# A change to a kernel

A Trainium2 kernel in Tile. Each change is traced through the code before it is run; then its result is given, and at the end why.

## The inputs

From the reference program:

~~~python
D_MODEL = 2048
BATCH = 1
SEQ = 256
DEPTH = 1
CHUNK = 64
PLE_DIM = 256
MIX_WIDTH = D_MODEL
SSM_WIDTH = MIX_WIDTH // 2
SSM_GROUP = 16
SSM_GROUPS = SSM_WIDTH // SSM_GROUP
SSM_STATE = 64
SB_WIDTH = MIX_WIDTH - SSM_WIDTH
SB_HEAD_DIM = 128
SB_HEADS = SB_WIDTH // SB_HEAD_DIM
Q_BLOCK = 128
D_FF = ((8 * D_MODEL // 3 + 255) // 256) * 256
EPS = 1e-6
DT_MIN = 1e-3
DT_MAX = 1e-1
LAMBDA_RE_MAX = -1e-4
kernel_name = "hybrid_s5_stickbreaking_macaron_layer"
_drawn_inputs = setup_inputs
def setup_inputs(seed: int = 0) -> dict:
    key = jax.random.key(seed)
    ks = iter(jax.random.split(key, 40))
    D, F = D_MODEL, D_FF
    G, H, P = SSM_GROUPS, SSM_GROUP, SSM_STATE
    def nrm(shape, scale):
        return scale * jax.random.normal(next(ks), shape, jnp.float32)
    def gain(n):
        return 1.0 + nrm((DEPTH, n), 0.02)
    n_idx = jnp.arange(P, dtype=jnp.float32)
    return {
        "x": nrm((BATCH, SEQ, D), 1.0),
        "p": nrm((DEPTH, BATCH, SEQ, PLE_DIM), 1.0),
        "ffn1_norm": gain(D),
        "ffn1_w_gate": nrm((DEPTH, D, F), D ** -0.5),
        "ffn1_w_up": nrm((DEPTH, D, F), D ** -0.5),
        "ffn1_w_down": nrm((DEPTH, F, D), F ** -0.5),
        "mix_norm": gain(D),
        "w_in": nrm((DEPTH, D, SSM_WIDTH + 3 * SB_WIDTH), D ** -0.5),
        "ssm_lambda_re": -0.5 + nrm((DEPTH, G, P), 0.01),
        "ssm_lambda_im": math.pi * jnp.broadcast_to(n_idx, (DEPTH, G, P)) + nrm((DEPTH, G, P), 0.01),
        "ssm_b_re": nrm((DEPTH, G, P, H), (2 * H) ** -0.5),
        "ssm_b_im": nrm((DEPTH, G, P, H), (2 * H) ** -0.5),
        "ssm_c_re": nrm((DEPTH, G, H, P), (2 * P) ** -0.5),
        "ssm_c_im": nrm((DEPTH, G, H, P), (2 * P) ** -0.5),
        "ssm_log_dt": jax.random.uniform(next(ks), (DEPTH, G), jnp.float32, math.log(DT_MIN), math.log(DT_MAX)),
        "ssm_d": nrm((DEPTH, SSM_WIDTH), 1.0),
        "ssm_w_glu": nrm((DEPTH, SSM_WIDTH, SSM_WIDTH), SSM_WIDTH ** -0.5),
        "ssm_b_glu": nrm((DEPTH, SSM_WIDTH), 0.01),
        "q_norm": gain(SB_HEAD_DIM),
        "k_norm": gain(SB_HEAD_DIM),
        "out_norm_ssm": gain(SSM_WIDTH),
        "out_norm_sb": gain(SB_WIDTH),
        "w_out": nrm((DEPTH, MIX_WIDTH, D), MIX_WIDTH ** -0.5),
        "ffn2_norm": gain(D),
        "ffn2_w_gate": nrm((DEPTH, D, F), D ** -0.5),
        "ffn2_w_up": nrm((DEPTH, D, F), D ** -0.5),
        "ffn2_w_down": nrm((DEPTH, F, D), F ** -0.5),
        "ple_norm": gain(D),
        "w_ple_gate": nrm((DEPTH, D, D), D ** -0.5),
        "w_ple_proj": nrm((DEPTH, PLE_DIM, D), PLE_DIM ** -0.5),
        "ple_post_norm": gain(D),
    }
def setup_inputs(seed=0):
    import zlib
    import numpy as np
    out = dict(_drawn_inputs(seed))
    spreads = {}
    factors = {'ffn1_norm': 7.188,
     'mix_norm': 4.053,
     'ssm_lambda_re': 200.0,
     'ssm_b_re': 3.282,
     'ssm_b_im': 3.354,
     'ssm_c_re': 3.289,
     'ssm_c_im': 3.296,
     'ssm_b_glu': 64.0,
     'q_norm': 8.0,
     'k_norm': 8.0,
     'out_norm_ssm': 58.72,
     'out_norm_sb': 51.536,
     'ffn2_norm': 24.95,
     'ple_norm': 64.0,
     'ple_post_norm': 200.0}
    for name, (base, spread) in spreads.items():
        noise = np.random.default_rng([zlib.crc32(name.encode()), seed]).standard_normal(out[name].shape)
        drawn = base * np.exp(spread * noise) if base else spread * noise
        out[name] = jnp.asarray(drawn.astype(out[name].dtype))
    for name, factor in factors.items():
        out[name] = (out[name] * factor).astype(out[name].dtype)
    return out
~~~

## The kernel

This version passes the check below. Parts that the changes do not touch are left out, as marked.

~~~python
import math
from contextlib import ExitStack, contextmanager
import concourse.bass as bass
import concourse.tile as tile
from concourse import mybir
from concourse._compat import with_exitstack
from concourse.masks import make_identity
F32 = mybir.dt.float32
F32R = mybir.dt.float32r
I32 = mybir.dt.int32
AF = mybir.ActivationFunctionType
ALU = mybir.AluOpType
AX = mybir.AxisListType
# ... lines 14 to 23 left out
NB = 512
# ... lines 25 to 28 left out
def layer_kernel(ctx: ExitStack, tc: tile.TileContext, a: dict, shapes: dict, out: bass.AP):
    nc = tc.nc
    _, T, D = shapes["x"]
# ... lines 32 to 38 left out
    TT = T // P
    ND = D // NB
    KD = D // P
    NF = F // NB
    NR = NG // 2
    NC = T // SL
    assert TT == 2 and NP == 64 and HC == 16 and DH == P and NC == 64 and SW == NH * DH
    cpool = ctx.enter_context(tc.tile_pool(name="const", bufs=1))
    smp = ctx.enter_context(tc.tile_pool(name="small", bufs=9))
    wp = ctx.enter_context(tc.tile_pool(name="wts", bufs=4))
    actp = ctx.enter_context(tc.tile_pool(name="act", bufs=1))
    comp = ctx.enter_context(tc.tile_pool(name="com", bufs=1))
# ... lines 51 to 57 left out
    def get(pool, tag, width=1024, bufs=1):
        return pool.tile([P, width], F32, tag=tag, name=uid(tag), bufs=bufs)
    def com(tag):
        return get(comp, tag, *{"sg": (1024, 1), "h": (1024, 2), "sq": (NB, 1), "mid": (2048, 1)}[tag])
# ... lines 62 to 67 left out
    def small(n=8):
        return smp.tile([P, 8], F32, tag="sm", name=uid("sm"))[:, :n]
# ... lines 70 to 78 left out
    def step():
        for g in list(beside):
            if next(g, beside) is beside:
# ... lines 82 to 85 left out
    def put_off(steps, fn, *args):
        def g():
            for _ in range(steps):
                yield
            fn(*args)
        return start(g())
    def pin(ins):
        return tc.keep_in_program_order(ins)
# ... lines 94 to 98 left out
    def make_masks():
        u = com("h")[:, :P]
# ... lines 101 to 106 left out
    def place_x():
        for t in range(TT):
            x = wp.tile([P, ND, NB], F32, tag="raw", name=uid("x"), bufs=5)
            xt[t][:] = [x[:, n, :] for n in range(ND)]
    def fetch_x(rows):
        place_x()
        for n in range(ND):
# ... lines 114 to 116 left out
    scr_x = dramp.tile([T, D], F32, name="scr_x")
# ... lines 118 to 120 left out
    def load_turned(n):
        turned = com("h" if n != 2 else "sg")
# ... lines 123 to 126 left out
    widths = [KD] * 4 + [NH] * 4 + [1] * 2
# ... lines 128 to 133 left out
    def split(hi, lo, src, scale=None, pinned=False):
        if scale is None:
# ... lines 136 to 142 left out
    def split_each(hi, lo, src, scales):
        for j, scale in enumerate(scales):
            nc.scalar.activation(hi[:, j], src[:, j], AF.Copy, scale=scale)
        for j, scale in enumerate(scales):
# ... lines 147 to 150 left out
    def rsqrt_mean(ss, n, width):
        ms = small(width)
        nc.vector.tensor_scalar(ms, ss, 1.0 / n, EPS, op0=ALU.mult, op1=ALU.add)
        r = small(width)
        nc.scalar.activation(r, ms, AF.Sqrt)
        nc.vector.reciprocal(r, r)
        t = small(width)
        nc.vector.tensor_tensor(out=t, in0=r, in1=r, op=ALU.mult)
        nc.vector.tensor_tensor(out=t, in0=t, in1=ms, op=ALU.mult)
        nc.vector.tensor_scalar(t, t, -0.5, 1.5, op0=ALU.mult, op1=ALU.add)
        nc.vector.tensor_tensor(out=r, in0=r, in1=t, op=ALU.mult)
        return r
# ... lines 163 to 184 left out
        ps = aux()
        for _ in range(n):
            pin(nc.tensor.matmul(ps[:, :P], lhsT=ones, rhs=ones, start=True, stop=True))
    def first_quarters(w, xn):
        rest = com("h")
        raws = [wp.tile([P, 4, NB], F32, tag="raw", name=uid("raw"), bufs=5) for _ in range(2)]
# ... lines 191 to 198 left out
        part = halves("n")
        parts = [[wp.tile([P, 2, NB], F32R, tag=s, name=uid(s)) for s in ("whi", "wlo")] for _ in range(2)]
        for j in range(4):
            xj = rest[:, (j - 1) * T : j * T] if j else gains[:, NCOL:]
            xhi, xlo = (u[:, j, :] for u in part)
# ... lines 204 to 214 left out
        xn.parts[0] = part
# ... lines 216 to 218 left out
    def weight_pair():
# ... lines 220 to 222 left out
        return [
            pool.tile([P, 2, NB], F32R, tag=s, name=uid(s), bufs=3 if pool is extra else None) for s in tags
# ... lines 225 to 230 left out
    def weight_split(raw, nk, own=None):
        for h in range(nk // 2):
            if own:
                hi, lo = (own.tile([P, 2, NB], F32R, name=uid(s)) for s in ("whi", "wlo"))
# ... lines 235 to 238 left out
    def weight_halves(w, k0, nk, n0, own=None):
        raw = wp.tile([P, 4, NB], F32, tag="raw", name=uid("raw"), bufs=5)
        src = w[k0 * P : (k0 + nk) * P, n0 : n0 + NB].rearrange("(j p) n -> p j n", p=P)
        nc.sync.dma_start(raw[:, :nk, :], src)
        return weight_split(raw, nk, own)
    def gemm_half(ps, half, ts, start, stop, cols=slice(0, NB)):
        (ahi, alo), (h, hi, lo) = half
        for j in range(2):
            for t in ts:
                lh = ahi[:, 2 * h + j, t * P : (t + 1) * P]
                ll = alo[:, 2 * h + j, t * P : (t + 1) * P]
                nc.tensor.matmul(ps[t], lhsT=lh, rhs=hi[:, j, cols], start=start and j == 0, stop=False)
                nc.tensor.matmul(ps[t], lhsT=ll, rhs=hi[:, j, cols], start=False, stop=False)
        for j in range(2):
            for t in ts:
                lh = ahi[:, 2 * h + j, t * P : (t + 1) * P]
                nc.tensor.matmul(ps[t], lhsT=lh, rhs=lo[:, j, cols], start=False, stop=stop and j == 1)
    def gemm_block(act, w, n0, nkt, first=()):
        ps = [acc(), acc()]
        for k0 in range(0, nkt, 4):
            part = act(k0 // 4)
            quarter = first[k0 // 4] if k0 // 4 < len(first) else weight_halves(w, k0, min(4, nkt - k0), n0)
            for half in list(quarter):
                k = k0 + 2 * half[0]
                gemm_half(ps, (part, half), range(TT), k == 0, k + 2 == nkt)
                if first and half[0] == 0 and k0 + 4 < nkt:
                    act(k0 // 4 + 1)
                step()
        return ps
    def gemm_pair(act, ws, nkt):
        ps = [[acc(), acc()] for _ in ws]
        last = nkt // 4 - 1
        for ks in (range(last - 1), (last - 1,), (last,)):
            for (w, n0), banks in zip(ws, ps):
                for k in ks:
                    part = act(k)
                    for half in list(weight_halves(w, 4 * k, 4, n0)):
                        gemm_half(banks, (part, half), range(TT), k + half[0] == 0, k == last and half[0] == 1)
                        step()
                if last in ks:
                    yield banks
    def gemm_resident(act, w, n0, nkt, own, own_k, parts=1):
        halves = []
        for k0 in range(0, nkt, 4):
            part = act(k0 // 4)
            for half in weight_halves(w, k0, min(4, nkt - k0), n0, own=own if k0 < own_k else None):
                halves.append((part, half))
        for t in range(TT):
            n = parts if t == TT - 1 else 1
            for c in range(n):
                ps = acc()[:, : NB // n]
                for i, half in enumerate(halves):
                    gemm_half({t: ps}, half, (t,), i == 0, i == len(halves) - 1, slice(c * NB // n, (c + 1) * NB // n))
                yield ps
    class Normed:
        def __init__(self, gain, laid=None, kinds="nnnn", late=1):
            self.early = ND - late
# ... lines 296 to 300 left out
            self.ss = [small(ND) for _ in range(TT)]
            self.r = None
        def block(self, n):
            if self.laid:
                ps = self.laid(n)
            elif n < self.early:
                if n % 2 == 0 or self.mid is None:
                    self.mid = com("mid")
# ... lines 309 to 311 left out
                out = com("h")
                for t in range(TT):
                    turn_blocks(mid, xt[t][n], t, 0, 4)
                soon = n >= ND - 2
# ... lines 316 to 334 left out
        def squares(self, n):
            for t in range(TT):
                pin(nc.scalar.activation(com("sq"), xt[t][n], AF.Square, accum_out=self.ss[t][:, n : n + 1]))
            if n == ND - 1:
                s = small(TT)
                for t in range(TT):
                    nc.vector.tensor_reduce(out=s[:, t : t + 1], in_=self.ss[t], axis=AX.X, op=ALU.add)
                self.r = rsqrt_mean(s, D, TT)
# ... lines 343 to 348 left out
    def whole_rows(pool, parts, pinned=False):
        hi, lo = parts
        u = pool.tile([P, 2, NB], F32, tag="sum", name=uid("whole"), bufs=2)
        added = nc.vector.tensor_tensor(
            out=u.rearrange("p j n -> p (j n)"), in0=hi.bitcast(F32).rearrange("p j t -> p (j t)"),
            in1=lo.bitcast(F32).rearrange("p j t -> p (j t)"), op=ALU.add,
        )
        if pinned:
            pin(added)
        return u.rearrange("p j n -> p (j n)").rearrange("p (j x b) -> p j x b", j=4, b=32)
    def sum_forms(pool, u, kind="n"):
        sums = pool.tile([P, 2, NB], F32, tag="sum", name=uid("rows"), bufs=2)
        s = sums.rearrange("p j n -> p (j n)").rearrange("p (z j x b) -> p z j x b", z=4, j=2, b=32)
        (a11, a21), (a12, a22) = ([u[:, k : k + 2, 4 * t : 4 * t + 4] for t in range(TT)] for k in (0, 2))
        for z, (x, y, op) in enumerate((
            (a21, a22, ALU.subtract), (s[:, 0], a11, ALU.subtract),
            (a11, a21, ALU.subtract), (a12, s[:, 1], ALU.add),
        )):
            nc.vector.tensor_tensor(out=s[:, z], in0=x, in1=y, op=op)
        both = halves(kind)
        split(*both, sums.rearrange("p j n -> p (j n)").rearrange("p (z t) -> p z t", z=4))
        return both
    class Seven:
        def __init__(self, act, sums, ws, pool, turns):
            self.act, self.sums, self.ws, self.pool, self.turns = act, sums, ws, pool, turns
            self.banks = {}
            self.begun = set()
        def bank(self, z):
            if z not in self.banks:
                if z in (1, 2, 4, 5):
                    self.banks[z] = acc()
                else:
                    double = aux()
                    for i, zz in enumerate((6, 7) if z in (6, 7) else (3, 8)):
                        self.banks[zz] = double[:, i * NB : (i + 1) * NB]
                    self.banks[6.7 if z in (6, 7) else 3.8] = double
            return self.banks[z]
        def begin(self, z):
            fresh = z not in self.begun
            self.begun.add(z)
            return fresh
        def product(self, z, left, src, final):
            self.multiply(z, left, self.prepare(src), final)
        def prepare(self, src):
            hi, lo = weight_pair()
            self.last = split(hi, lo, src)
            return hi, lo
        def multiply(self, z, left, parts, final):
            hi, lo = parts
            ps = self.bank(z)
            begin = self.begin(z)
            lh, ll = left
            for j in range(2):
                nc.tensor.matmul(ps, lhsT=lh[j], rhs=hi[:, j], start=begin and j == 0, stop=False)
# ... lines 403 to 406 left out
            t = self.pool.tile([P, 2, NB], F32, tag="sum", name=uid("sum"), bufs=2)
            nc.vector.tensor_tensor(out=t, in0=x, in1=y, op=ALU.add)
            return t
        def load(self, kb):
            raws = []
            for w, n0 in self.ws:
                raw = wp.tile([P, 4, NB], F32, tag="raw", name=uid("raw"), bufs=5)
                nc.sync.dma_start(
                    raw, w[4 * kb * P : 4 * (kb + 1) * P, n0 : n0 + NB].rearrange("(j p) n -> p j n", p=P)
# ... lines 416 to 418 left out
        def lefts(self, kb):
            parts, sums = self.act(kb), self.sums(kb)
# ... lines 421 to 425 left out
        def single(self, kb, one, six, seven):
            b11, b21, b12, b22 = self.load(kb)
            whole, summed = self.lefts(kb)
            final = shared
# ... lines 430 to 437 left out
            nc.scalar.copy(one, self.bank(1))
            self.banks[6] = self.bank(1)
# ... lines 440 to 445 left out
            copied, rest = self.last
            with tc.issue_after(rest):
                added = nc.vector.tensor_tensor(out=six, in0=self.bank(6), in1=one, op=ALU.add)
            with tc.issue_after(copied), tc.issue_after(added.ins):
                parts = self.prepare(b12)
            self.banks[7] = self.bank(1)
            self.multiply(7, summed(2), parts, final)
            put_off(0, nc.vector.tensor_tensor, seven, self.bank(7), six, ALU.add)
            step()
        def chunk(self, kb, final=()):
            if ring[0] is None:
                ring[:] = [self.turns, 0]
            b11, b21, b12, b22 = self.load(kb)
            whole, summed = self.lefts(kb)
            t1 = self.add(b11, b12)
            nc.gpsimd.dma_start(b12, b22, accum_op=ALU.add)
            self.product(1, whole(0, 0), b11, final)
            self.product(5, summed(0), t1, final)
            step()
            t2 = self.add(t1, b22)
            self.product(6, summed(1), t2, final)
            t4 = self.add(t2, b21)
            self.product(4, whole(1, 1), t4, final)
            step()
            self.product(2, whole(1, 0), b21, final)
            self.product(3, summed(3), b22, final)
            copied, rest = self.last
            step()
            with tc.issue_after(copied), tc.issue_after(rest):
                self.product(7, summed(2), b12, final)
            step()
        def column(self, side, kbs, final=False):
            zs = ((2, 4), (3, 8))[side]
            w, n0 = self.ws[side]
            for kb in kbs:
                part = self.act(kb)
                for half in list(weight_halves(w, 4 * kb, 4, n0)):
                    end = final and kb == kbs[-1] and half[0] == 1
                    for t in range(TT):
                        ps = self.bank(zs[t])
                        gemm_half({t: ps}, (part, half), (t,), self.begin(zs[t]), end)
                    step()
    shared = (1, 5, 6, 7)
    def ffn(i, xn, nxt, bg=None):
        wg, wu, wd = (a[f"ffn{i}_w_{s}"][0] for s in ("gate", "up", "down"))
# ... lines 491 to 494 left out
        sevens = pools.enter_context(sums_phase(f"sums{i}"))
# ... lines 496 to 498 left out
        turns = sevens
        sums = []
        mids = {}
        def turned(hp, f, hh):
            pair, n_pair = f // 2, min(2, NF - f // 2 * 2) * 4
            if f % 2 == 0:
                mids[pair] = com("mid")[:, : 128 * TT * n_pair].rearrange(
                    "p (q t f b) -> p q t f b", q=4, t=TT, b=32
                )
            for t in range(TT):
                turn_blocks(mids[pair], hh[:, t * NB : (t + 1) * NB], t, f % 2 * 4, 4)
            if f % 2 or f == NF - 1:
                hf = get(hp, f"hT{pair}", T * n_pair)
                turn_quarters(hf, mids[pair], 8)
                hT.append(by_tile(hf, n_pair))
        for f in range(NF):
            for kb, (at, steps) in enumerate(((2, 8), (5, 11))):
                if bg and f == at:
                    put_off(steps, lambda kb: sums.append(sum_forms(sevens, whole_rows(sevens, xn(kb), pinned=True), "h")), kb)
# ... lines 518 to 523 left out
            if f >= early or f in alone:
                sg, hh = com("sg"), com("h")
                gate_cols, up_cols = ([u[:, t * NB : (t + 1) * NB] for t in range(TT)] for u in (sg, hh))
                def opened(s, g=gate_cols, u=up_cols):
                    nc.scalar.copy(g[0], s.bank(1))
                    nc.vector.tensor_tensor(out=u[0], in0=s.bank(6), in1=g[0], op=ALU.add)
                    nc.vector.tensor_tensor(out=u[1], in0=s.bank(7), in1=u[0], op=ALU.add)
                def gated(s, g=gate_cols, u=up_cols, hh=hh):
                    for z, (ps, other) in enumerate(((s.bank(2), g[0]), (s.bank(4), u[1]))):
                        nc.vector.tensor_tensor(out=g[z], in0=ps, in1=other, op=ALU.add)
                        nc.scalar.activation(g[z], g[z], AF.Silu, scale=xn.rs(z))
                    v = hh.rearrange("p (t n) -> p t n", t=TT)
                    nc.vector.tensor_tensor(
                        out=v, in0=s.bank(5).unsqueeze(1).to_broadcast([P, TT, NB]), in1=v, op=ALU.subtract
                    )
                s = Seven(xn, lambda kb: sums[kb], ((wg, f * NB), (wu, f * NB)), sevens, turns)
                if f == 0:
                    sums.append(sum_forms(sevens, whole_rows(sevens, xn(0))))
                    s.column(0, (1,))
                    s.column(1, (1,))
                    s.chunk(0, shared)
                    put_off(0, opened, s)
                    s.column(0, (2,))
                    s.column(1, (2,))
                    s.column(0, (3,), True)
                    sums.append(sum_forms(sevens, whole_rows(sevens, xn(1))))
                elif f in alone:
                    s.single(0, gate_cols[0], *up_cols)
                    s.column(0, (1, 2, 3), True)
                else:
                    s.chunk(0)
                    s.column(0, (2, 3))
                    s.chunk(1, (*shared, 2, 4))
                    put_off(0, opened, s)
                put_off(0, gated, s)
                def ended(s, g=gate_cols, u=up_cols, hh=hh, f=f, hp=hp):
                    nc.vector.tensor_tensor(out=hh, in0=s.banks[3.8], in1=hh, op=ALU.add)
# ... lines 561 to 565 left out
                s.column(1, (1, 2, 3) if f in alone else (2, 3) if f else (3,), True)
# ... lines 567 to 571 left out
            def gate():
# ... lines 573 to 575 left out
            if f == 0:
                warm_up(10)
                first = first_quarters(wg, xn)
            pg = gemm_block(xn, wg, f * NB, KD, first)
            sg = com("sg")
            if f == 0:
                for n in range(ND):
                    put_off(n, load_x, n)
                    put_off(n + 2, xn.squares, n)
                put_off(6, gate)
            else:
                gate()
            pu = gemm_block(xn, wu, f * NB, KD)
            if prep and f == 0:
                start(prep)
            hh = com("h")
# ... lines 592 to 606 left out
        def opened(s, n):
            sg = com("sg")
            one, six = sg[:, :NB], sg[:, NB:]
            nc.scalar.copy(one, s.bank(1))
            nc.vector.tensor_tensor(out=six, in0=s.bank(6), in1=one, op=ALU.add)
            gather(xt[0][n], one, 0.5)
            for t in range(TT):
                gather(xt[t][n + 1], s.bank(5), 0.5)
            gather(xt[0][n + 1], six, -0.5)
            nc.vector.tensor_tensor(out=one, in0=s.bank(7), in1=six, op=ALU.add)
            gather(xt[1][n], one, 0.5)
            gather(xt[1][n + 1], one, -0.5)
# ... lines 619 to 624 left out
        parts, forms = {}, {}
        def kept(kb):
            if kb not in parts:
                if len(parts) == 2:
                    del parts[next(iter(parts))]
                parts[kb] = act(kb)
            return parts[kb]
        def summed(kb):
            if kb not in forms:
                forms[kb] = sum_forms(sevens, rows(kb))
            return forms.pop(kb) if kb == 0 or n else forms[kb]
        for n in range(0, ND, 2):
            def end(side):
                m = n + side
                for t, z in enumerate(((2, 4), (3, 8))[side]):
                    gather(xt[t][m], s.bank(z), 0.5)
                put_off(0 if m == ND - 2 or m == ND - 1 and m < nxt.early else 2, nxt.block, m)
            s = Seven(kept, summed, ((wd, n * NB), (wd, (n + 1) * NB)), sevens, turns)
            plan = plans[n // 2]
            left = sum(kind == "s" for kind, _ in plan)
            for kind, kb in plan:
                final = (kind, kb) == plan[-1]
                if kind == "f":
                    forms[kb] = sum_forms(sevens, rows(kb))
                    continue
                if kind == "s":
                    left -= 1
                    s.chunk(kb, () if left else shared)
                    if not left:
                        put_off(0, opened, s, n)
                    continue
                for side in range(2):
                    s.column(side, (kb,) if kind == "c" else kb[:: 1 - 2 * side], final)
# ... lines 658 to 667 left out
    def s5_prep(pools):
# ... lines 669 to 672 left out
        scratch = get(base, "s5s", 32 * NR)
# ... lines 674 to 677 left out
        par = get(base, "par", 3 * NR)
# ... lines 679 to 759 left out
        cft = get(base, "cft", 2 * P)
        cfv = cft.rearrange("p (e s q i m) -> p s i q m e", e=2, s=SL, q=NQ, i=2)
        for i, v in enumerate((qr, qi)):
# ... lines 763 to 766 left out
        ps = aux()
# ... lines 768 to 784 left out
        rot = get(sub, "rot", 2 * NR * NC).rearrange("p (i r c) -> p i r c", i=2, c=NC)
# ... lines 786 to 788 left out
        while k < NC:
            for r0, r1 in ((0, NR),) if k < NC // 2 else ((0, NR // 2), (NR // 2, NR)):
# ... lines 791 to 793 left out
                for e in (e1r, e1i):
                    tv.append(get(sub, f"t{len(tv)}")[:, : 2 * n * k].rearrange("p (i r c) -> p i r c", i=2, r=n))
# ... lines 796 to 815 left out
        hq = get(base, "hq").rearrange("p (j l c) -> p j l c", j=2, l=8)
        dd = get(base, "dd", 16 * HC)
        nc.sync.dma_start(dd, a["ssm_d_laid"])
        sub = subs.enter_context(phase("laid"))
        vq = get(sub, "vq", 2 * 9 * HC).rearrange("p (i r) -> p i r", i=2)
        nc.gpsimd.memset(vq, 0.0)
        cfs = scr_coef.rearrange("(g s q x) c -> g s q (x c)", g=2, s=SL, q=NQ)
        def load(q):
            bc, bt, coef = get(sub, "bc", 512, 2), get(sub, "bt"), get(sub, "coef")
# ... lines 825 to 831 left out
        def temps(n):
            return [get(sub, f"t{i}")[:, :n] for i in range(2)]
# ... lines 834 to 836 left out
        for q in range(NQ):
# ... lines 838 to 847 left out
            ce = get(sub, "ce", 2 * 8 * (SL + 1) * HC).rearrange("p (i r k h) -> p i k r h", i=2, r=8, k=SL + 1)
# ... lines 849 to 876 left out
            for i, u in enumerate(both):
# ... lines 878 to 882 left out
            m1 = get(sub, "m1")
# ... lines 884 to 912 left out
    def u_block(pool, n, ps, xn):
        us = com("sg")
# ... lines 915 to 917 left out
    def u_turn(pool, n, us):
        ub = get(pool, "ub")
# ... lines 920 to 925 left out
    def u_part(pool, n, ub):
        ua[n] = get(pool, f"ua{n}")
# ... lines 928 to 931 left out
    def s5_main(pool, zpool):
# ... lines 933 to 936 left out
        def load(q, names):
            for n in names:
                ld[q][n] = get(pool, n, 1024, 2 if n == "rot" else 1)
                nc.sync.dma_start(ld[q][n], scr[n][q])
        m3 = get(pool, "m3", NR * 64).rearrange("p (r c) -> p r c", r=NR)
# ... lines 942 to 948 left out
        def decays(q):
            ld[q]["dec"] = get(pool, "dec")
# ... lines 951 to 976 left out
        def forth(q):
            u, ps = st[q]
            ta, tb = (get(pool, "rt", bufs=3) for _ in range(2))
# ... lines 980 to 982 left out
        def scan(q):
# ... lines 984 to 987 left out
            g = get(pool, "rt", bufs=3)
# ... lines 989 to 992 left out
        def back(q):
            u, g = st[q]
            tc_, td, pr = (get(pool, "rt", bufs=3) for _ in range(3))
# ... lines 996 to 1005 left out
        def outputs(q):
# ... lines 1007 to 1017 left out
            for r in range(4):
                even, own, other = (o + (r % 2 * 2 + r // 2) * NC for o in (0, 256, 512))
                inside(2 * r + 1, own, start=True, stop=True)
                through(1, 0, r, 1, other, start=True)
                inside(2 * r, even, start=True)
                through(1, 1, r, 1, other, stop=True)
# ... lines 1024 to 1026 left out
        def fetch(q):
            yo = com("sq")[:, :256]
# ... lines 1029 to 1034 left out
        def gelu(q):
            if q == 0:
                zs.append(com("mid").rearrange("p (r q w) -> p r q w", r=4, q=NQ))
# ... lines 1038 to 1042 left out
        def channels():
            zt.append(get(zpool, "zt", 2048).rearrange("p (s b c) -> p s b c", s=SL, c=NC))
# ... lines 1045 to 1065 left out
    HB = NB // DH
    def qk_block(pool, dst, n, ps, xn, scale):
        qs, sq = com("sg"), com("h")
# ... lines 1069 to 1071 left out
        ss = small(2 * HB)
        nc.vector.tensor_reduce(out=ss, in_=sq.rearrange("p (h d) -> p h d", d=DH), axis=AX.X, op=ALU.add)
        r = rsqrt_mean(ss, DH, 2 * HB)
# ... lines 1075 to 1087 left out
    def qk_scale(pool, dst, n, pt, scale):
        dst[n] = get(pool, f"{'q' if dst is qT else 'k'}{n}")
        copy = nc.scalar.activation(dst[n], pt, AF.Copy, scale=scale)
        if dst is kT and n == 1:
            pin(copy)
    def attn_scores(pool, begins):
# ... lines 1094 to 1100 left out
        def scores(hp):
            n, h0 = hp // 2, (hp % 2) * 2
# ... lines 1103 to 1108 left out
            for j in range(2):
                hs = (h0 + j) * T
# ... lines 1111 to 1119 left out
        def exps(hp):
            ps, sp = st[hp], get(pool, "sp", W, 2)
# ... lines 1122 to 1147 left out
        def weights(hp):
            sbp[hp] = get(pool, f"w{hp}", W)
            nc.scalar.activation(sbp[hp], st[hp][0][:, :W], AF.Exp)
        for hp, b in enumerate(begins):
            for steps, stage in ((0, scores), (2, exps), (4, logs), (5, parts), (7, passes), (9, weights)):
                put_off(b + steps, stage, hp)
    def rms(steps, sq_acc, n):
        res = []
        def sums():
# ... lines 1157 to 1161 left out
            ss = small(TT)
            nc.vector.tensor_copy(ss, ps[:, : 2 * P].rearrange("p (t o) -> p t o", t=2)[:, :, 0])
            res.append(rsqrt_mean(ss, n, TT))
        put_off(steps, sums)
        return res
    def add_square(pool, total, src, first):
        if first:
            nc.scalar.activation(total, src, AF.Square)
        else:
            sq = get(pool, "sqp", T, 6)
            nc.scalar.activation(sq, src, AF.Square)
            nc.gpsimd.tensor_tensor(out=total, in0=total, in1=sq, op=ALU.add)
    def attn_out(pool, n, parts, sq_acc):
        ps = aux()
# ... lines 1176 to 1203 left out
    def glu(pool, zs):
        w = a["ssm_w_glu"][0]
        sq_acc = get(pool, "sqg", T)
        parts = []
        for n in range(SW // NB):
            ps = [acc(), acc()]
            for k0 in range(0, SW // P, 4):
                zhi, zlo = zs[k0 // 4]
                for h, hi, lo in weight_halves(w, k0, 4, n * NB):
                    for part in range(2):
                        for j in range(2):
                            kt = k0 + 2 * h + j
                            for c in range(4):
# ... lines 1217 to 1219 left out
                                if part == 0:
# ... lines 1221 to 1234 left out
            sg, y = com("sg"), com("h")
# ... lines 1236 to 1242 left out
                su = sg.rearrange("p (c s t k) -> p c s t k", c=4, s=SL, t=TT)[:, :, :, t, :]
                zu = zt[0][:, :, 4 * n : 4 * n + 4, t * NC // TT : (t + 1) * NC // TT].rearrange("p s c k -> p c s k")
                yu = y.rearrange("p (c t s k) -> p c s t k", c=4, s=SL, t=TT)[:, :, :, t, :]
                nc.vector.tensor_tensor(out=yu, in0=su, in1=zu, op=ALU.mult)
            split_each(
                hi, lo, y.rearrange("p (c t) -> p c t", t=T), [col("out_norm_ssm", 4 * n + c) for c in range(4)]
            )
            for c in range(4):
                add_square(pool, sq_acc, y[:, c * T : (c + 1) * T], 4 * n + c == 0)
            parts.append((hi, lo))
        return parts, rms(5, sq_acc, SW)
    n1, nm, n2, npl = Normed("ffn1_norm", load_turned), Normed("mix_norm"), Normed("ffn2_norm", kinds="hhnn", late=0), Normed("ple_norm", late=0)
    ffn(1, n1, nm, s5_prep)
    w_in = a["w_in"][0]
    q0, k0, v0 = SW, SW + NH * DH, SW + 2 * NH * DH
    mix, s5p, atp = ExitStack(), ExitStack(), ExitStack()
    mixp = mix.enter_context(phase("mix"))
    pool = s5p.enter_context(phase("s5"))
    s5_main(pool, mixp)
    for n in range(2):
        u_block(pool, n, gemm_block(nm, w_in, n * NB, KD), nm)
    q_scale = small(1)
    nc.vector.tensor_scalar(q_scale, col("q_norm", 0), DH ** -0.5, None, op0=ALU.mult)
    for n in range(2):
        qk_block(mixp, qT, n, gemm_block(nm, w_in, q0 + n * NB, KD), nm, q_scale)
        qk_block(mixp, kT, n, gemm_block(nm, w_in, k0 + n * NB, KD), nm, col("k_norm", 0))
    s5p.close()
    pool = atp.enter_context(phase("attn"))
    zs, ysb = [], []
    sqa = get(pool, "sqa", T)
    put_off(11, glu_in, zs, 0)
    put_off(13, glu_in, zs, 1)
    attn_scores(pool, (6, 7, 16, 19))
    put_off(16, attn_out, pool, 0, ysb, sqa)
    vt = [get(pool, f"v{t}") for t in range(TT)]
    def values(n, ps):
        for t in range(TT):
            pin(nc.scalar.activation(vt[t][:, n * NB : (n + 1) * NB], ps[t], AF.Copy, scale=nm.rs(t)))
    for n in range(2):
        put_off(2, values, n, gemm_block(nm, w_in, v0 + n * NB, KD))
    put_off(12, attn_out, pool, 1, ysb, sqa)
    yss, rss = glu(pool, zs)
    rsb = rms(9, sqa, NH * DH)
    w_out = a["w_out"][0]
    sides = [w_out[side * SW : (side + 1) * SW, :] for side in range(2)]
    both = gemm_pair(lambda k: yss[k], [(sides[0], n * NB) for n in range(2)], SW // P)
    for n, side in ((0, 0), (1, 0), (0, 1), (1, 1), (2, 0), (2, 1), (3, 0), (3, 1)):
        y, r = ((yss, rss), (ysb, rsb))[side]
        ps = next(both) if n < 2 and not side else gemm_block(lambda k: y[k], sides[side], n * NB, SW // P)
        for t in range(TT):
            nc.vector.scalar_tensor_tensor(
                out=xt[t][n], in0=ps[t], scalar=r[0][:, t : t + 1], in1=xt[t][n], op0=ALU.mult, op1=ALU.add
            )
        if side:
            for t in range(TT):
                nc.gpsimd.dma_start(scr_x[t * P : (t + 1) * P, n * NB : (n + 1) * NB], xt[t][n])
            put_off(0 if n == ND - 1 else 2, n2.block, n)
    atp.close()
    mix.close()
    ffn(2, n2, npl)
    fin = ctx.enter_context(phase("ple"))
    pT = [fin.tile([P, PD // P, T], F32R, name=f"pT{i}") for i in range(2)]
    pg = get(fin, "pg", D)
    def fetch_p():
        rows = com("sq")
        nc.sync.dma_start(rows, a["p_turned"])
        split(pT[0], pT[1], rows.rearrange("p (j t) -> p j t", t=T))
    def fetch_gain():
        nc.sync.dma_start(pg, a["ple_post_norm"][0].partition_broadcast(P))
        put_off(5, nc.scalar.activation, pg, pg, AF.Copy, 0.0, -0.5)
    put_off(7, fetch_gain)
    put_off(12, fetch_p)
    ss = [small(ND) for _ in range(TT)]
    es = [get(fin, f"e{n}") for n in range(ND)]
    def ple(n, t, gate, proj):
        sl = slice(t * NB, (t + 1) * NB)
        nc.vector.tensor_tensor(out=gate[:, sl], in0=proj, in1=gate[:, sl], op=ALU.mult)
        nc.scalar.activation(com("sq"), gate[:, sl], AF.Square, accum_out=ss[t][:, n : n + 1])
        nc.vector.tensor_tensor(
            out=es[n][:, sl], in0=gate[:, sl], in1=pg[:, n * NB : (n + 1) * NB], op=ALU.mult
# ... lines 1323 to 1392 stand in the diff
    nc.vector.tensor_reduce(out=early, in_=ss[t][:, : ND - 1], axis=AX.X, op=ALU.add)
    nc.vector.tensor_scalar(early, early, 1.0 / D, EPS, op0=ALU.mult, op1=ALU.add)
    cols = [slice(t * NB + c * W, t * NB + (c + 1) * W) for c in range(2)]
    def es_part(c):
        pin(nc.gpsimd.tensor_tensor(
            out=es[n][:, cols[c]], in0=gate[:, cols[c]], in1=pg[:, n * NB + c * W : n * NB + (c + 1) * W], op=ALU.mult
        ))
    for c, (ahead, total) in enumerate(((early, part), (part, ms))):
        pin(nc.vector.tensor_tensor(out=gate[:, cols[c]], in0=next(projs), in1=gate[:, cols[c]], op=ALU.mult))
        square = small(1)
        pin(nc.vector.scalar_tensor_tensor(
            out=com("sq")[:, :W], in0=gate[:, cols[c]], scalar=1.0, in1=gate[:, cols[c]], op0=ALU.mult, op1=ALU.mult,
            accum_out=square,
        ))
        if c:
            pin(nc.vector.tensor_scalar(total, square, 1.0 / D, ahead, op0=ALU.mult, op1=ALU.add))
        else:
            pin(nc.gpsimd.tensor_scalar(total, square, 1.0 / D, ahead, op0=ALU.mult, op1=ALU.add))
        es_part(c)
    by_pe = 2
    both = aux()
    pin(nc.tensor.matmul(both[:, :NB], lhsT=ident, rhs=xt[t][by_pe], start=True, stop=False, skip_group_check=True))
    for _ in range(10):
        pin(nc.tensor.matmul(
            both[:, NB:], lhsT=ident_r, rhs=pT[0].rearrange("p j t -> p (j t)"), start=True, stop=True,
            skip_group_check=True,
        ))
    both = both[:, :NB]
    pin(nc.scalar.activation(root, ms, AF.Sqrt))
    pin(nc.vector.reciprocal(r, root))
    pin(nc.vector.scalar_tensor_tensor(out=tmp, in0=r, scalar=ms, in1=r, op0=ALU.mult, op1=ALU.mult))
    pin(nc.vector.scalar_tensor_tensor(out=r, in0=tmp, scalar=-3.0, in1=r, op0=ALU.add, op1=ALU.mult))
    diag = own.tile([P, P], F32, name="diag")
    nc.scalar.activation(diag, ident, AF.Copy, scale=r)
    nc.tensor.matmul(
        both, lhsT=diag, rhs=es[by_pe][:, t * NB : (t + 1) * NB], start=False, stop=True, skip_group_check=True
    )
    for n_ in range(ND):
        if n_ != by_pe:
            add(t, n_, r)
    nc.scalar.copy(xt[t][by_pe], both)
    nc.scalar.dma_start(out[0, t * P : (t + 1) * P, by_pe * NB : (by_pe + 1) * NB], xt[t][by_pe])
_INS = ["x", "not_ahead", "ffn1_w_gate", "ffn1_w_up", "ffn1_w_down", "w_in", "ssm_w_glu", "w_out", "ffn2_w_gate", "ffn2_w_up",
        "ffn2_w_down", "w_ple_gate", "w_ple_proj", "ple_post_norm", "turned", "p_turned", "ssm_par",
        "ssm_bc", "ssm_b_turned",
        "ssm_d_laid"]
def steps_order(n):
    import numpy as np
    return np.arange(n).reshape(-1, P // SL, SL).transpose(0, 2, 1).reshape(-1)
def laid_out(inputs):
    import numpy as np
    a = {n: np.asarray(v) for n, v in inputs.items()}
    def turned(v):
        return v.T.reshape(-1, P, v.shape[0]).transpose(1, 0, 2).reshape(P, -1)
    def halves(v):
        v = v.reshape(-1, 2, *v.shape[1:]).copy()
        v[1::2] = v[1::2, ::-1].copy()
        v = v.reshape(-1, 4, 2, *v.shape[1:]).swapaxes(1, 2).reshape(v.shape)
        return np.moveaxis(v, 0, 2).reshape(P, v.shape[0], *v.shape[3:])
    def eights(re, im):
        v = np.stack([halves(re), halves(im)], 2)
        return v.reshape(P, v.shape[1] // 8, -1)
    b = [a[n][0] for n in ("ssm_b_re", "ssm_b_im")]
    c = [a[n][0].transpose(0, 2, 1) for n in ("ssm_c_re", "ssm_c_im")]
    bt = np.stack(b).reshape(2, -1, 8, 2, *b[0].shape[1:]).transpose(3, 5, 1, 0, 2, 4)
    bt = np.repeat(bt.reshape(2, 1, bt.shape[1], -1), SL, 1).reshape(P, -1)
    d = a["ssm_d"][0].reshape(-1, 2, b[0].shape[2]).copy()
    d[1::2] = d[1::2, ::-1].copy()
    dl = np.zeros((4, 2 * d.shape[2], 2, d.shape[0] // 4, d.shape[2]), d.dtype)
    for h in range(d.shape[2]):
        dl[:, h, :, :, h] = d[:, :, h].reshape(-1, 4, 2).transpose(1, 2, 0)
    states = a["ssm_lambda_re"].shape[2]
    order = steps_order(a["x"].shape[1])
    x = a["x"][0][order]
    step = order[:P]
    return {
        "x": x[None],
        "not_ahead": (step[:, None] >= step[None, :]).astype(np.float32),
        "turned": np.concatenate([*(a[n][0].reshape(-1, P).T for n in COLUMNS), turned(x)], 1),
        "p_turned": turned(a["p"][0, 0][order]),
# ... lines 1473 to 1498 left out
~~~

## The check

Each version is built for the chip and then run in the instruction-level simulator with its race detector on. The run must end, and the outputs must be finite and agree with the reference within bounds. A version can fail by a data race, a semaphore race, a deadlock, NaN or inf, wrong values, a read of memory that it has not written, or a refusal by the build. The simulator fills memory that was never written with NaN and refuses most reads of bytes that still belong to an earlier tile. Tile gives a tile its slot at its first write; tiles of one tag take their slots in the order in which the code first writes them, while other ready work may be reordered; a deadlock over slots is found when the kernel is built.

## Change 1, to the kernel above

~~~diff
--- before.py
+++ after.py
@@ -1323,70 +1323,83 @@
         )
     def sigmoid(sg, t, ps):
         return nc.scalar.activation(sg[:, t * NB : (t + 1) * NB], ps, AF.Sigmoid, scale=npl.rs(t))
-    def gate_block(ps):
-        gate = com("h")
-        for t in range(TT):
-            sigmoid(gate, t, ps[t])
-        return gate
     def proj_block(n, gate):
         ps = gemm_block(lambda k: pT, a["w_ple_proj"][0], n * NB, PD // P)
         for t in range(TT):
             ple(n, t, gate, ps[t])
     wg = a["w_ple_gate"][0]
-    g0, g1 = es[2:]
-    h0, h1 = ([g[:, t * NB : (t + 1) * NB] for t in range(TT)] for g in (g0, g1))
-    def opened(s):
+    gates = es[2:]
+    def columns(pair):
+        return ([g[:, t * NB : (t + 1) * NB] for t in range(TT)] for g in gates[2 * pair : 2 * pair + 2])
+    def opened(s, pair):
+        h0, h1 = columns(pair)
         nc.scalar.copy(h0[0], s.bank(1))
         nc.vector.tensor_tensor(out=h1[0], in0=s.bank(6), in1=h0[0], op=ALU.add)
         nc.vector.tensor_tensor(out=h1[1], in0=s.bank(7), in1=h1[0], op=ALU.add)
-    def crossed(s):
-        v = g1.rearrange("p (t n) -> p t n", t=TT)
+    def gated(s, pair):
+        h0, h1 = columns(pair)
+        v = gates[2 * pair + 1].rearrange("p (t n) -> p t n", t=TT)
+        nc.vector.tensor_tensor(out=h0[0], in0=s.bank(2), in1=h0[0], op=ALU.add)
+        nc.vector.tensor_tensor(out=h0[1], in0=s.bank(4), in1=h1[1], op=ALU.add)
+        for t in range(TT):
+            sigmoid(gates[2 * pair], t, h0[t])
         nc.vector.tensor_tensor(
             out=v, in0=s.bank(5).unsqueeze(1).to_broadcast([P, TT, NB]), in1=v, op=ALU.subtract
         )
-    def gated(s):
-        for t, (ps, other) in enumerate(((s.bank(2), h0[0]), (s.bank(4), h1[1]))):
-            nc.vector.tensor_tensor(out=h0[t], in0=ps, in1=other, op=ALU.add)
-            sigmoid(g0, t, h0[t])
-        crossed(s)
     with sums_phase("sums3") as sevens:
         forms = {1: sum_forms(sevens, whole_rows(sevens, npl(1)), "h")}
+        def second_form():
+            forms[2] = sum_forms(sevens, whole_rows(sevens, npl(2)), "h")
         s = Seven(npl, forms.get, ((wg, 0), (wg, NB)), sevens, sevens)
         s.column(0, (0,))
         s.column(1, (0,))
         s.chunk(1, shared)
-        put_off(0, opened, s)
+        put_off(0, opened, s, 0)
         s.column(0, (2,))
         s.column(1, (2,))
         s.column(0, (3,), True)
-        put_off(0, gated, s)
+        put_off(0, gated, s, 0)
+        put_off(2, second_form)
         s.column(1, (3,), True)
-        nc.vector.tensor_tensor(out=g1, in0=s.banks[3.8], in1=g1, op=ALU.add)
+        nc.vector.tensor_tensor(out=gates[1], in0=s.banks[3.8], in1=gates[1], op=ALU.add)
         for t in range(TT):
-            sigmoid(g1, t, h1[t])
+            sigmoid(gates[1], t, gates[1][:, t * NB : (t + 1) * NB])
+        s = Seven(npl, forms.get, ((wg, 2 * NB), (wg, 3 * NB)), sevens, sevens)
+        gates += [com("h"), com("h")]
+        s.chunk(1)
+        s.column(0, (0, 3))
+        s.chunk(2, (*shared, 2, 4))
+        opened(s, 1)
+        gated(s, 1)
     own = ctx.enter_context(phase("own"))
-    proj_block(0, g0)
-    proj_block(1, g1)
-    proj_block(2, gate_block(gemm_block(npl, wg, 2 * NB, KD)))
+    for n in range(ND - 1):
+        proj_block(n, gates[n])
+    gate = gates[n + 1]
     n = ND - 1
-    gate = com("h")
-    gates = gemm_resident(npl, a["w_ple_gate"][0], n * NB, KD, own, KD - 8)
+    last = [(npl(kb), half) for kb in (0, 3) for half in weight_halves(wg, 4 * kb, 4, n * NB, own=own)]
     projs = gemm_resident(lambda k: pT, a["w_ple_proj"][0], n * NB, PD // P, own, PD // P, 2)
+    def last_gate(t):
+        z = (3, 8)[t]
+        for part, half in last:
+            gemm_half({t: s.bank(z)}, (part, half), (t,), s.begin(z), half is last[-1][1])
+        g = gate[:, t * NB : (t + 1) * NB]
+        pin(nc.vector.tensor_tensor(out=g, in0=s.bank(z), in1=g, op=ALU.add))
+        pin(sigmoid(gate, t, g))
     def add(t, n_, r):
         x, g = xt[t][n_], es[n_][:, t * NB : (t + 1) * NB]
         nc.vector.scalar_tensor_tensor(out=x, in0=g, scalar=r, in1=x, op0=ALU.mult, op1=ALU.add)
         nc.sync.dma_start(out[0, t * P : (t + 1) * P, n_ * NB : (n_ + 1) * NB], x)
     t = 0
-    sigmoid(gate, t, next(gates))
+    last_gate(t)
     ple(n, t, gate, next(projs))
-    s = small(1)
-    nc.vector.tensor_reduce(out=s, in_=ss[t], axis=AX.X, op=ALU.add)
-    r = rsqrt_mean(s, D, 1)
+    total = small(1)
+    nc.vector.tensor_reduce(out=total, in_=ss[t], axis=AX.X, op=ALU.add)
+    r = rsqrt_mean(total, D, 1)
     nc.vector.tensor_scalar(r, r, -2.0, None, op0=ALU.mult)
     for n_ in range(ND):
         add(t, n_, r)
     t = 1
-    pin(sigmoid(gate, t, next(gates)))
+    last_gate(t)
     pin(nc.scalar.activation(small(1), ones[:, :1], AF.Sqrt))
     W = NB // 2
     early, part, ms, root, r, tmp = (small(1) for _ in range(6))
~~~

### Trace

**Step 1. The hunks in order.**
- `gate_block` goes. `gates = es[2:]` and `columns(pair)` replace `g0, g1, h0, h1`.
- `opened(s, pair)` and `gated(s, pair)` become general. They touch Seven banks 1, 2, 4, 5, 6, 7 and the gate tiles.
- `second_form` fills `forms[2]` through `whole_rows` and `sum_forms`. These touch tag `"sum"` (bufs=2) in pool `sevens` and an `"h"` pair of halves. It is queued by `put_off(2, second_form)`.
- A second `Seven` for columns 2 and 3 runs `chunk(1)`, `column(0, (0, 3))`, `chunk(2, ...)`, then `opened`/`gated` directly. `gates` gains two `com("h")` tiles.
- `proj_block` loops over n = 0..2. `last` holds resident weights in `own`, and `last_gate(t)` finishes banks 3 and 8.
- `s = small(1)` is renamed `total`, so `s` still names the Seven.

**Step 2. Gate tiles.** `es` has ND = 4 entries, so `gates` starts as `[es[2], es[3]]` and ends with four. `columns(0)` takes gates 0 and 1; `columns(1)` takes gates 2 and 3. Both new `com("h")` tiles fit the tag's two slots as long as no third is requested while they live. `proj_block(2, gates[2])` and the tail use exactly these two. After the loop n = 2, so `gates[n + 1]` is `gates[3]`.

When `proj_block(2)` writes `es[2]`, gate 0 (the same tile) was last used by `proj_block(0)`. The tail writes `es[3]`, which is gate 1, last used by `proj_block(1)`. Program order gives the dependencies, so this place closes.

**Step 3. Does the second Seven compute the right products?** K parts are 0..3. Parts 1 and 2 go through the seven products. Parts 0 and 3 go to side 0 by `column(0, (0, 3))` and to side 1 by `last_gate` over `for kb in (0, 3)`, two halves each. Every part is covered once for each side.

Bank 3 is begun by `chunk(1)`, so `s.begin(3)` is false at t = 0 and the sum goes on. Bank 8 is fresh at t = 1, so it starts its own bank, which is the other half of `double`. By the Trainium skill's PSUM page a starting matmul clears bits over its own 2 KiB bank only, so bank 3 is not disturbed. `chunk(2, (*shared, 2, 4))` marks the last matmuls of 1, 5, 6, 7, 2 and 4. Bank 3 gets its stop on `half is last[-1][1]`. The values look sound.

**Step 4. PSUM slots.** One Seven asks for `acc()` for 1, 2, 4 and 5, and for two double `aux()` tiles. The second Seven asks for its own set after the first one's readers are queued. `opened` and `gated` of pair 0 are queued with 0 yields, so they run at the first step after queuing. Bank 3.8 of pair 0 is read by the line just after its column. The number of slots stands in lines left out. Projections meanwhile use only `acc()`, and 3.8 stays held. The aux of 6.7 is released after `opened`, so the later `aux()` for `both` has a candidate. No fault shows here.

**Step 5. When does `second_form` run?** In `put_off`, `g()` does `for _ in range(steps): yield` and then `fn(*args)`. Each `step()` advances every generator with one `next`. With steps = 2 the first `next` meets yield 1, the second meets yield 2, and the third runs the function. `start` stands in lines left out. A `start` that only appends is what a useful `put_off(0, ...)` needs.

After the queuing line the code runs `s.column(1, (3,), True)`. It has one kb and `nk = 4`, so two halves, each ending in `step()`. Step 1: `gated` runs and `second_form` yields. Step 2: `second_form` yields again. The `tensor_tensor` into `gates[1]` and the sigmoids call no step. The third step is therefore the first `step()` inside `s.chunk(1)` of the second Seven.

**Step 6. What is live at that step?** The lines of `chunk` run in this order:
- `t1 = self.add(b11, b12)` takes a tile of tag `"sum"` from `self.pool`, which is `sevens`, with bufs=2.
- `self.product(1, ...)` and `self.product(5, summed(0), t1, final)` follow.
- `step()` runs here.
- `t2 = self.add(t1, b22)` reads t1 again and writes a new `"sum"` tile.

At the step, `whole_rows(sevens, npl(2), ...)` takes `u`, tag `"sum"`, in the same pool. `sum_forms` then takes `sums`, the same tag again.

First writes of the tag in code order: t1, u, sums, t2. The two earlier tiles of `forms[1]` and those of the first Seven's chunk can be released by then, so they hold nothing.

**Step 7. Run the two slots by hand.**
- t1 takes slot A. Its last reader is the add that makes t2.
- u takes slot B. Its readers are the four `tensor_tensor` ops that write `sums[:, z]`.
- sums needs a slot. B is freed only after sums has been written from u. A is freed only after the t2 add has read t1.
- The t2 add needs a slot for its own output, and its first write comes after that of sums.

Could t2 overtake sums? First writes of one tag keep code order. Even if it did, A and B are both occupied and t2 would have no slot. Could u be written later, leaving B for t2? That same order puts u before t2. So sums waits for t2, and t2 waits for sums and for a slot. The cycle is closed.

**Step 8. Do other uses escape it?** `forms = {1: ...}` before the first Seven asks for u and sums with no t1 live. In `ffn`, at f == 0, `sums.append(sum_forms(...))` is called between columns, not inside a chunk. The down projection calls `sum_forms` from the plan or through `summed` in `lefts`, before `t1` exists. The step inside `chunk` is the only one printed here that comes between t1 and its second reader. Within `chunk` t1 and t2 use exactly two slots, with none to spare.

If `start` advanced the generator once at queuing, the function would run at the second column step, before t1. Then no cycle would form. That reading makes `put_off(0, gated, s, 0)` an immediate call, which would leave the delay without purpose. The line is unseen, so some doubt remains.

**Step 9. The remaining places.** `last_gate` pins a DVE add on bank z and an ACT sigmoid on `g`. The matmuls for t = 1 write bank 8 while bank 3 is read, and these are different banks. GpSimd touches no PSUM in the added lines. `own` now holds four resident hi/lo pairs for the gate, as `KD - 8` gave before. `last` asks only `npl(0)` and `npl(3)`, which stay live.

**Step 10. Weighing.** The arithmetic, banks and gate tiles hold up. The one fault is the third step falling inside `chunk(1)`, where t1 and u fill both `"sum"` slots and sums can get neither. It holds on every schedule and is found when slots are assigned at build. The forecast is a deadlock over slots. What could overturn it is the unseen body of `start`.

Verdict before the run: it deadlocks (chance of passing: 17 in 100).

### Result

The version deadlocked.

~~~text
DeadlockException: Deadlock detected!
Tile raw_2819_15110 (needed by I-15111, InstDMACopy from kernel.py::242) is waiting for a slot of tag 'raw' of pool 'wts' (bufs=5); all of that tag's slots are held by raw_2785_14978, raw_2786_14980, raw_2814_15076, x_2342_12725, x_2343_12726.
Tile rows_2795_15009 (needed by I-15010, InstTensorTensor from kernel.py::367) is waiting for a slot of tag 'sum' of pool 'sums3' (bufs=2); all of that tag's slots are held by sum_2787_14982, whole_2794_15007.
If the tiles on a line above must be live at the same time, raise bufs= for their tag or give some of them another tag.
  line 1506, in kernel: with tile.TileContext(nc) as tc:
~~~

## Trying a fix

Steps 5 to 7 found it: `sum_2787` is t1, `whole_2794` is u, `rows_2795` is sums, the third claim on two slots of `sums3`. The `raw` line is likely a consequence. `second_form` must run outside every chunk; queued after `chunk(1)`, it also follows the last use of `forms[1]`.

~~~diff
--- before.py
+++ after.py
@@ -1360,5 +1360,4 @@
         s.column(0, (3,), True)
         put_off(0, gated, s, 0)
-        put_off(2, second_form)
         s.column(1, (3,), True)
         nc.vector.tensor_tensor(out=gates[1], in0=s.banks[3.8], in1=gates[1], op=ALU.add)
@@ -1368,4 +1367,5 @@
         gates += [com("h"), com("h")]
         s.chunk(1)
+        put_off(0, second_form)
         s.column(0, (0, 3))
         s.chunk(2, (*shared, 2, 4))
~~~

The form is now made at the first step of `column(0, (0, 3))`, after t1, t2 and t4 have all had their readers in code, and three steps before `chunk(2)` needs `forms[2]`. A column takes no `"sum"` tile, so two slots suffice. What stays open is a second fault behind the first: `raw` has only three slots beside the two x tiles, and the counts for PSUM and halves are left out. The rest of the trace argues for a pass. Chance of passing: 82 in 100.

The patched version passed the check.

The run confirms that this order gets past slot assignment and gives right values; it was not run on a chip. The patch cures the fault: `u` and `sums` now come after t1, t2 and t4 in the order of the tag, so neither stands between t1 and the t2 add. "must run outside every chunk" is too strong: at the chunk's second `step()`, t1, t2 and t4 have had their readers in code. No other printed place needs mending.

## Why change 1 failed

The deciding rule is that tiles of one tag are first written in code order, so t2 cannot pass the waiting sums, and t1 keeps its slot until the t2 add has read it. The rule comes from the check's description. Before the change these lines were safe because the phase's one `sum_forms` ran before any chunk, with no t1 live.

On a chip. The build stops while the instructions are being ordered, so no program exists and nothing reaches a chip.

The trace in hindsight. The forecast was right, and steps 5 to 7 decided it. The message bears out the holders they named. It also settles step 8's doubt over the unseen `start`: the function ran after t1 was written, so queuing did not use up a yield. The trace did not foresee the `raw` line; the patched version passed with that tag's slots unchanged, which fits a consequence of the same stall. Step 4 rested on left-out PSUM slot counts, and step 9's "which stay live" on unseen code of `Normed`; the patched version passed with both as they were. Step 8 passed over the deferred `sum_forms` that `ffn` queues with `put_off(steps, ...)`; whether a chunk can be open when it fires depends on left-out lines, and the version before the change passed with it.

To carry over. When a deferred helper takes tiles of a tag that a stepped routine also uses, count the remaining `step()` calls to find where it fires, and count the slots there: a tile still waiting for a reader whose own output comes later in the tag's order keeps its slot, so the helper's tiles must make do with the slots that are left.
